# A change to a kernel

A Trainium2 kernel in raw Bass. Each change is traced through the code before it is run; then its result is given, and at the end why.

## The inputs

From the reference program:

~~~python
D_MODEL = 1024
BATCH = 1
SEQ = 256
DEPTH = 2
GRID_W = 64
CTX_LEN = 256
N_HEADS = 16
QK_NOPE = 64
QK_ROPE = 32
ROPE_FREQS = QK_ROPE // 4
V_HEAD = 64
Q_LORA = 256
KV_LORA = 128
ROPE_THETA = 10000.0
ATTN_DIM = N_HEADS * V_HEAD
SM_SCALE = (QK_NOPE + QK_ROPE) ** -0.5
Q_BLOCK = 128
F_GROUPS = 4
F_GROUP_DIM = 128
FOURIER_DIM = F_GROUPS * F_GROUP_DIM
OFF_KV = Q_LORA
OFF_KR = OFF_KV + KV_LORA
OFF_F = OFF_KR + QK_ROPE
OFF_G = OFF_F + FOURIER_DIM
IN_COLS = OFF_G + 2 * D_MODEL
D_FF = 2816
N_EXPERTS = 8
TOP_K = 2
D_FF_EXPERT = 3584
N_DENSE = (DEPTH + 1) // 2
N_MOE = DEPTH // 2
ALPHA = (2 * DEPTH) ** 0.25
BETA = (8 * DEPTH) ** -0.25
LN_EPS = 1e-6
RMS_EPS = 1e-6
kernel_name = "hybrid_mla_fnet_moe_diffusion_block"
_drawn_inputs = setup_inputs
def setup_inputs(seed: int = 0) -> dict:
    key = jax.random.key(seed)
    ks = jax.random.split(key, 32)
    def nrm(k, shape, scale):
        return jax.random.normal(k, shape, jnp.float32) * scale
    D = D_MODEL
    return {
        "x": nrm(ks[0], (BATCH, SEQ, D), 1.0),
        "c": nrm(ks[1], (BATCH, D), 1.0),
        "ctx": nrm(ks[2], (BATCH, CTX_LEN, D), 1.0),
        "c_ctx": nrm(ks[3], (D,), 1.0),
        "w_mod": nrm(ks[4], (DEPTH, D, 6 * D), 0.5 * D ** -0.5),
        "b_mod": nrm(ks[5], (DEPTH, 6 * D), 0.02),
        "w_in": nrm(ks[6], (DEPTH, D, IN_COLS), D ** -0.5),
        "g_q": 1.0 + nrm(ks[7], (DEPTH, Q_LORA), 0.02),
        "w_uq": nrm(ks[8], (DEPTH, Q_LORA, N_HEADS * (QK_NOPE + QK_ROPE)), Q_LORA ** -0.5),
        "g_kv": 1.0 + nrm(ks[9], (DEPTH, KV_LORA), 0.02),
        "w_uk": nrm(ks[10], (DEPTH, KV_LORA, N_HEADS * QK_NOPE), KV_LORA ** -0.5),
        "w_uv": nrm(ks[11], (DEPTH, KV_LORA, N_HEADS * V_HEAD), BETA * KV_LORA ** -0.5),
        "w_ao": nrm(ks[12], (DEPTH, ATTN_DIM, D), ATTN_DIM ** -0.5),
        "w_fo": nrm(ks[13], (DEPTH, FOURIER_DIM, D), BETA * FOURIER_DIM ** -0.5),
        "w_out": nrm(ks[14], (DEPTH, D, D), BETA * D ** -0.5),
        "ln1_g": 1.0 + nrm(ks[15], (DEPTH, D), 0.02),
        "ln1_b": nrm(ks[16], (DEPTH, D), 0.02),
        "ln2_g": 1.0 + nrm(ks[17], (DEPTH, D), 0.02),
        "ln2_b": nrm(ks[18], (DEPTH, D), 0.02),
        "w_ff_gate": nrm(ks[19], (N_DENSE, D, D_FF), D ** -0.5),
        "w_ff_up": nrm(ks[20], (N_DENSE, D, D_FF), BETA * D ** -0.5),
        "w_ff_down": nrm(ks[21], (N_DENSE, D_FF, D), BETA * D_FF ** -0.5),
        "w_router": nrm(ks[22], (N_MOE, D, N_EXPERTS), D ** -0.5),
        "b_router": nrm(ks[23], (N_MOE, N_EXPERTS), 0.01),
        "w_e_gate": nrm(ks[24], (N_MOE, N_EXPERTS, D, D_FF_EXPERT), D ** -0.5),
        "w_e_up": nrm(ks[25], (N_MOE, N_EXPERTS, D, D_FF_EXPERT), BETA * D ** -0.5),
        "w_e_down": nrm(ks[26], (N_MOE, N_EXPERTS, D_FF_EXPERT, D), BETA * D_FF_EXPERT ** -0.5),
    }
def setup_inputs(seed=0):
    import zlib
    import numpy as np
    out = dict(_drawn_inputs(seed))
    spreads = {}
    factors = {'ctx': 8.0,
     'c_ctx': 8.0,
     'b_mod': 8.0,
     'g_q': 8.0,
     'w_uq': 8.0,
     'g_kv': 8.0,
     'w_uk': 8.0,
     'w_uv': 6.343,
     'w_ao': 6.248,
     'b_router': 57.254}
    for name, (base, spread) in spreads.items():
        noise = np.random.default_rng([zlib.crc32(name.encode()), seed]).standard_normal(out[name].shape)
        drawn = base * np.exp(spread * noise) if base else spread * noise
        out[name] = __import__('jax').numpy.asarray(drawn.astype(out[name].dtype))
    for name, factor in factors.items():
        out[name] = (out[name] * factor).astype(out[name].dtype)
    return out
~~~

## The kernel

This version passes the check below. Parts that the changes do not touch are left out, as marked.

~~~python
from contextlib import ExitStack
import numpy as np
import concourse.bass as bass
from concourse import mybir
ALU = mybir.AluOpType
ACT = mybir.ActivationFunctionType
AX = mybir.AxisListType
F32 = mybir.dt.float32
F32R = mybir.dt.float32r
I32 = mybir.dt.int32
U32 = mybir.dt.uint32
P = 128
D = 1024
KD = D // P
SEQ = 256
# ... lines 16 to 18 left out
DEPTH = 2
HEADS = 16
NOPE = 64
# ... lines 22 to 24 left out
Q_LORA = 256
# ... lines 26 to 32 left out
D_FF = 2816
FT = D_FF // P
# ... lines 35 to 39 left out
SLOTS = 4
SLOT = 2048
HIS = 3
# ... lines 43 to 46 left out
E_SLOTS = SLOTS + 2
assert JOB_CHUNKS % E_SLOTS == 0 and JOB_CHUNKS % HIS == 0
LIGHT = {"h": P // 2, "q": P // 4}
HALVES = {c: P // m for c, m in LIGHT.items()}
# ... lines 51 to 77 left out
def job_chunks():
    order = []
# ... lines 80 to 86 left out
CHUNK_OF = {c: n for n, c in enumerate(JOB_ORDER)}
assert len(JOB_ORDER) == JOB_CHUNKS
def block_order(kinds):
    seen = {c: 0 for c in LIGHT}
    order = []
# ... lines 92 to 96 left out
def expert_plan(two):
    after = [[] for _ in range(JOB_CHUNKS)]
# ... lines 99 to 106 left out
    first = "h" if two else "q"
# ... lines 108 to 153 left out
def body_chunks(plan):
    chunks, freed = [], []
# ... lines 156 to 165 left out
    return chunks, freed
# ... lines 167 to 169 left out
RING_AT = {two: {c: n for n, c in enumerate(CHUNKS[two])} for two in PLANS}
FREED_AT = {two: {c: n for n, c in enumerate(FREED[two])} for two in PLANS}
BODY = {two: len(CHUNKS[two]) for two in PLANS}
RING = {True: 9, False: 7}
assert all(BODY[two] % RING[two] == 0 for two in PLANS) and BODY[False] == 2 * JOB_CHUNKS
TURNS = {two: 16 * BODY[two] // RING[two] for two in PLANS}
def ring_chunks(w):
    chunks = []
    def mod(l, cb):
        v = w["w_mod"][l].rearrange("(h k p) n -> h p k n", h=2, p=P)
        for h in range(2):
            chunks.append((("mod", l, cb, h), [(0, (4, 512), v[h, :, :, cb * 512:(cb + 1) * 512])]))
    def rows(name, v, k, c0, n):
        chunks.append((name, [(0, (k, n), v.rearrange("(k p) n -> p k n", p=P)[:, :, c0:c0 + n])]))
    for cb in EARLY_MOD:
        mod(0, cb)
    for l in range(DEPTH):
# ... lines 187 to 193 left out
        for g in range(4):
# ... lines 195 to 197 left out
            chunks.append((("heads", l, g), [(0, (2, 4 * QK), uq), (2 * 4 * QK, (256,), uk),
                                             (2 * 4 * QK + 256, (256,), uv)]))
        for u, (kind, jj) in enumerate(MERGE):
            src, k, c0 = {"ga": (w_in, KD, OFF_G), "gf": (w_in, KD, OFF_G + D), "ao": (w["w_ao"][l], KD, 0),
# ... lines 202 to 206 left out
        for dh in range(2):
            for kk in range(2):
                chunks.append((("out", l, dh, kk), [(0, (4, 512), v[kk, :, :, dh * 512:(dh + 1) * 512])]))
        if l == 0:
            for fp in range(FT // 2):
                rows(("fg", fp), w["w_ff_gate"][0], KD, fp * 256, 256)
                rows(("fu", fp), w["w_ff_up"][0], KD, fp * 256, 256)
                if 2 <= fp < 8:
                    mod(1, fp - 2)
            down = w["w_ff_down"][0].rearrange("(f p) n -> p f n", p=P)
            for half in (1, 0):
                for fg, n in DOWN:
                    for dh in range(2):
                        chunks.append((("fd", half, fg, dh), [(0, (n, 512), down[:, fg:fg + n, dh * 512:(dh + 1) * 512])]))
    return chunks
DOWN = [(0, FT % 4)] + [(f, 4) for f in range(FT % 4, FT, 4)]
assert FT % 4 and FT % 2 == 0
IN_ORDER = ((0, 1, 2, 3), (0, 2, 3, 1))
MERGE = [(kind, jj) for kind in ("ga", "gf", "ao", "fo") for jj in range(4)]
GATE_BLOCKS = (4, 5, 10, 11)
EARLY_MOD = (0, 2, 1, 3)
FOURIER_MOD = {1: 4, 4: 5}
MERGE_MOD = {2: 6, 4: 7, 6: 8, 8: 9, 10: 10, 12: 11}
def merged_plan(l):
    streams = (0, 1) if l == 0 else (1,)
    tiles, units = [], []
    for g in range(4):
        for pair in range(2):
            for s in streams:
                u = len(units)
                units.append((g, pair, s))
# ... lines 238 to 240 left out
    for i in range(len(tiles) + 4):
        if i < len(tiles):
            plan.append(("score", i))
        if 1 <= i <= len(tiles):
            plan.append(("norm", i - 1))
        if 2 <= i < len(tiles) + 2:
            plan.append(("turn", i - 2))
        if i >= 6 and i % 4 == 2:
            plan.append(("pv", i // 4 - 1))
        if i >= 7 and i % 4 == 3:
            plan.append(("take", i // 4 - 1))
        g, at = divmod(i, per_group)
        if g < 3:
            step = per_group // 8
            if at % step == step - 1:
                plan.append(("fill", g + 1, at // step))
    return plan, tiles, units
def build(nc, w, out):
    ctx = ExitStack()
    with ctx:
        def sem(name):
            return ctx.enter_context(nc.semaphore(name))
# ... lines 263 to 266 left out
        x_res = ctx.enter_context(nc.sbuf_tensor("x_res", [P, TT, D], F32))
        at_x = nc.sbuf_base - 4 * TT * D
        w_hi = ctx.enter_context(nc.sbuf_tensor("w_hi", [P, HIS, SLOT], F32R))
        ring = ctx.enter_context(nc.sbuf_tensor("ring", [P, SLOTS, SLOT], F32))
        h_t = ctx.enter_context(nc.sbuf_tensor("h_t", [P, KD, NTOK], F32))
        at_ht = nc.sbuf_base - 4 * KD * NTOK
        at_ring = at_ht - 4 * SLOTS * SLOT
        assert (E_SLOTS - SLOTS) * SLOT <= KD * NTOK
# ... lines 275 to 338 left out
        w_lo = over("w_lo", [P, E_SLOTS, SLOT], at_ring)
# ... lines 340 to 342 left out
        a_hi = over("a_hi", [P, 2, 4, SEQ], at_a)
        a_lo = over("a_lo", [P, 2, 4, SEQ], at_a + 4 * 2 * 4 * SEQ)
# ... lines 345 to 469 left out
        lo_dve, lo_pool = sem("lo_dve"), sem("lo_pool")
        w_used = sem("w_used")
# ... lines 472 to 524 left out
        def of_light(name):
            return {c: sem(f"{name}_{c}") for c in LIGHT}
# ... lines 527 to 532 left out
        chunks = ring_chunks(w)
        n_static = len(chunks)
        index_of = {name: n for n, (name, _) in enumerate(chunks)}
        arrive = []
        per_slot = [0] * max(RING.values())
        for n, (_, dmas) in enumerate(chunks):
# ... lines 539 to 541 left out
        splits_before = [sum(is_split[:n]) for n in range(n_static + 1)]
        n_split = splits_before[n_static]
        split_list = [n for n in range(n_static) if is_split[n]]
        q_ffn = splits_before[index_of[("fg", 0)]]
        q_end = splits_before[index_of[("in", 1, 0)]]
        def slot_view(n, c0, shape):
            size = int(np.prod(shape))
            v = ring[:, n % SLOTS, c0:c0 + size]
            return v.rearrange("p (k n) -> p k n", k=shape[0]) if len(shape) == 2 else v
# ... lines 551 to 558 left out
        def chain(tiles):
            tiles = list(tiles)
            steps = []
            for i, t in enumerate(tiles):
                steps.append(("A", t))
                if i:
                    steps.append(("B", tiles[i - 1]))
# ... lines 566 to 578 left out
        mod_at = {b: n for n, b in enumerate(mod_order)}
# ... lines 580 to 582 left out
        def _(sp):
            def load_x(t):
                src = w["ctx"][0] if t < 2 else w["x"][0]
                sp.dma_start(x_res[:, t, :], src[(t % 2) * P:(t % 2 + 1) * P, :]).then_inc(x_in[t], 16)
            sp.dma_start(small[:, :], w["small"]).then_inc(small_in, 16)
            load_x(0)
            load_x(1)
            sp.dma_start(const[:, :], w["const"]).then_inc(const_in, 16)
            load_x(2)
            load_x(3)
            def load(n):
                last = n - SLOTS
                if last >= 0 and is_split[last]:
                    sp.wait_ge(w_used, splits_before[last] + 1)
                elif last >= 0:
                    sp.wait_ge(slot_free, last - splits_before[last] + 1)
                for c0, shape, src in chunks[n][1]:
                    sp.dma_start(slot_view(n, c0, shape), src).then_inc(landed[n % SLOTS], 16)
            def load_ln(i, g, b):
                for a, v in ((0, g), (1, b)):
                    dst = ln_last[a] if i == 3 else ln_rows[:, a, :]
                    sp.dma_start(dst, v.partition_broadcast(P)).then_inc(ln_in, 16)
            for n in range(n_static):
                if n == index_of[("in", 0, 0)]:
                    sp.dma_start(bmod[:, :], w["b_mod"].rearrange("l (c n) -> (l c) n", n=512)).then_inc(bmod_in, 16)
                for l in range(DEPTH):
                    if n == index_of[("out", l, 0, 0)]:
                        sp.wait_ge(g_mm, 32 * l + 24)
                        load_ln(2 * l, w["ln1_g"][l], w["ln1_b"][l])
                if n == index_of[("fd", 1, 0, 0)]:
                    sp.wait_ge(x_new, 4)
                    load_ln(1, w["ln2_g"][0], w["ln2_b"][0])
                load(n)
            def pair_body(two, g, twos, total):
                base, _ = in_body(sp, two, g, twos)
                at = {"e": g, **{c: slot_at(light_at(two, c, g, twos, total)) for c in (("h", "q") if two else ("q",))}}
                src = {c: w["experts"][bass.ds(sp.value_load(job_ei[0:1, bass.ds(s, 1)], min_val=0, max_val=NE - 1), 1)]
                       for c, s in at.items()}
                for n, (c, i) in enumerate(CHUNKS[two]):
                    slot = n % RING[two]
                    if n >= RING[two]:
                        sp.wait_ge(w_used, base + (n_split + FREED_AT[two][CHUNKS[two][n - RING[two]]] + 1))
                    else:
                        left = min(BODY[k] - FREED_AT[k][CHUNKS[k][n - RING[k]]] - 1 for k in PLANS)
                        sp.wait_ge(w_used, base + (n_split - left))
                    sp.dma_start(e_slot[slot], src[c][0, i]).then_inc(landed[slot], 16)
            sp.wait_ge(y_mm, 8 + 4)
            sp.dma_start(route_c, w["route"]).then_inc(route_in, 16)
            sp.dma_start(b_rout, w["b_router"][0].partition_broadcast(P)).then_inc(route_in, 16)
            sp.wait_ge(x_new, norms_before[4])
            load_ln(3, w["ln2_g"][1], w["ln2_b"][1])
            sp.wait_ge(slot_free, n_static - n_split)
            sp.wait_ge(w_used, n_split)
            sp.wait_ge(r_mm, 2)
            twos, ones, total = job_counts(sp)
            with sp.Fori(0, twos) as g:
                pair_body(True, g, twos, total)
            with sp.Fori(0, ones) as i:
                pair_body(False, sp.snap(i + twos), twos, total)
            for t in range(2):
                sp.wait_ge(x_new, norms_before[4] + t + 1)
                sp.dma_start(out[0, t * P:(t + 1) * P, :], x_res[:, 2 + t, :]).then_inc(out_done, 16)
            sp.wait_ge(out_done, 32)
        @block.tensor
        def _(pe):
            pending = []
            def mm(o, lhs, rhs, start, stop, sig=None, free=None, **kw):
                ins = pe.matmul(o, lhs, rhs, start=start, stop=stop, **kw)
                if free is not None:
                    pending.append(free)
                if sig is not None:
                    ins.then_inc(sig, 1)
                elif pending:
                    ins.then_inc(pending.pop(0), 1)
                return ins
            def mm3(o, lhs, rhs, start, stop, sig=None, free=None, **kw):
                mm(o, lhs[0], rhs[0], start, False, **kw)
                mm(o, lhs[0], rhs[1], False, False, **kw)
                mm(o, lhs[1], rhs[0], False, stop, sig=sig, free=free, **kw)
            def parts(q, slot, shape):
                size = int(np.prod(shape))
                return [v[:, i, 0:size].rearrange("p (k n) -> p k n", k=shape[0])
                        for v, i in ((w_hi, q % HIS), (w_lo, slot))]
            def split_chunk(name, shape):
                q = splits_before[index_of[name]]
                pe.wait_ge(lo_dve, q + 1)
                pe.wait_ge(lo_pool, q + 1)
                return parts(q, index_of[name] % SLOTS, shape)
            def arrived(name):
                n = index_of[name]
                pe.wait_ge(landed[n % SLOTS], arrive[n])
                return n
            def mod_block(b):
                l, cb = b
                n = mod_at[b]
                if n >= 1:
                    pe.wait_ge(mod_copied, n)
                for h in range(2):
                    v = slot_view(arrived(("mod", l, cb, h)), 0, (4, 512))
                    for k in range(4):
                        end = h == 1 and k == 3 and cb not in GATE_BLOCKS
                        mm(psum[32 * k:32 * k + 32, 4, :], c_act[:, 4 * h + k, :], v[:, k, :],
                           start=(h == 0), stop=(h == 1 and (k > 0 or cb not in GATE_BLOCKS)),
                           sig=mod_acc if end else None, free=slot_free if k == 3 else None, skip_group_check=True)
# ... lines 687 to 706 left out
            def turn_first(t):
# ... lines 708 to 711 left out
                for half in range(2):
                    for k in range(4):
                        ins = pe.transpose(psum[:, FIRST_BANK[t] + half, k * P:(k + 1) * P],
                                           xn_first[:, t, (4 * half + k) * P:(4 * half + k + 1) * P], ident)
                    ins.then_inc(xn_turned[half], 1)
            def turn_tile(use, i, t):
                n = tiles_before[use] + i
                pe.wait_ge(xn_ready, n + 1)
                for half in range(2):
                    if n >= 1:
                        reader = ht_act if half == 0 or (use == 1 and i >= 1) else ht_dve
# ... lines 723 to 726 left out
                    ins.then_inc(xn_turned[half], 1)
# ... lines 728 to 730 left out
            def project_latents():
                pe.wait_ge(ht_act, tiles_before[2] + 2)
                pe.wait_ge(ht_dve, tiles_before[2] + 2)
                for i in range(6):
# ... lines 735 to 738 left out
                    for k in range(KD):
                        last = k == KD - 1
                        mm(psum[:, 4 + i % 2, CTX:NTOK], v[:, k, c0:c0 + P], h_t[:, k, CTX:NTOK],
                           start=(k == 0), stop=last, sig=in_mm if last else None,
                           free=slot_free if last and i % 2 else None)
            def project_keys():
# ... lines 745 to 747 left out
                for i, (c0, part0, m) in enumerate(((0, 0, P), (P, 64, ROPE))):
                    pe.wait_ge(f1_act, 8 + 1 + i)
                    for k in range(KD):
                        last = k == KD - 1
                        mm(psum[part0:part0 + m, i, :], v[:, k, c0:c0 + m], h_t[:, k, :], start=(k == 0), stop=last,
                           sig=in_mm if last else None, free=slot_free if last and i else None)
            def input_projection(l):
# ... lines 755 to 758 left out
                for i, (ch, c0, part0, full) in enumerate(groups):
                    name = ("in", l, ch)
                    shape = (KD, 160 if ch == 1 else 256)
# ... lines 762 to 769 left out
                    for k in range(KD):
                        last = k == KD - 1
                        mm(psum[part0:part0 + m, i % 4, a:NTOK], v[:, k, c0:c0 + m], h_t[:, k, a:NTOK],
                           start=(k == 0), stop=last, sig=in_mm if last else None,
                           free=slot_free if last and i in (1, 3, 5, 7) else None)
# ... lines 775 to 784 left out
            def first(l, n):
# ... lines 786 to 835 left out
            def attention(l):
# ... lines 837 to 840 left out
                def fill(g, i):
# ... lines 842 to 867 left out
                    else:
                        for kt in range(2):
                            t = 2 * (i - 6) + kt
                            mm(psum[:, b, kt * 256:(kt + 1) * 256], lat_kv[:, t * P:(t + 1) * P], uv,
                               start=True, stop=True, sig=fill_mm if kt == 1 else None,
                               free=slot_free if i == 7 and kt == 1 else None)
                def score(c):
                    u, g, h, _, s, qt = tiles[c]
# ... lines 876 to 915 left out
            def merge(l):
# ... lines 917 to 919 left out
                for u, (kind, jj) in enumerate(MERGE):
# ... lines 921 to 926 left out
                    for i in range(2):
# ... lines 928 to 932 left out
                        for k in range(kn):
# ... lines 934 to 942 left out
                            last = k == kn - 1
                            mm3(psum[:, n % 4, a:NTOK], [y[:, k, i * P:(i + 1) * P] for y in v], x,
                                start=(k == 0), stop=last, sig=g_mm if last else None,
                                free=w_used if last and i == 1 else None)
# ... lines 947 to 950 left out
            def output_projection(l):
                pe.wait_ge(mod_done, mod_at[(l, 11)] + 1)
                for dh in range(2):
                    for kk in range(2):
                        v = split_chunk(("out", l, dh, kk), (4, 512))
# ... lines 956 to 958 left out
                        for i, t in enumerate(range(t0[l], TT)):
                            cols = slice(t * P, (t + 1) * P)
                            for k in range(4):
                                last = kk == 1 and k == 3
                                kc = 4 * kk + k
                                mm3(psum[:, 4 - 4 * dh + i, :], (m_hi[:, kc, cols], m_lo[:, kc, cols]),
                                    [x[:, k, :] for x in v], start=(kk == 0 and k == 0), stop=last,
                                    sig=y_mm if last else None, free=w_used if t == TT - 1 and k == 3 else None)
            def dense_mixer():
                pe.wait_ge(ht_act, tiles_before[2])
                pe.wait_ge(ht_dve, tiles_before[2])
                for fp in range(FT // 2):
                    for m, kind in enumerate(("fg", "fu")):
                        v = split_chunk((kind, fp), (KD, 256))
                        for i in range(2):
                            if fp >= 1:
                                pe.wait_ge(fa_done, 2 * fp - 1 + i)
                            for k in range(KD):
                                last = k == KD - 1
                                mm3(psum[:, 2 * m + i, :], [x[:, k, i * P:(i + 1) * P] for x in v],
                                    (h_hi[:, k, :], h_lo[:, k, :]), start=(k == 0), stop=last,
                                    sig=(fg_mm, fu_mm)[m] if last else None, free=w_used if last and i == 1 else None)
# ... lines 981 to 983 left out
                        mod_block((1, fp - 2))
                for hx, half in enumerate((1, 0)):
                    for i, (fg, n) in enumerate(DOWN):
                        g = len(DOWN) * hx + i
                        if g == 0:
                            pe.wait_ge(mod_done, mod_at[(1, 5)] + 1)
                        pe.wait_ge(as_hi, g + 1)
                        pe.wait_ge(as_lo, g + 1)
                        for dh in range(2):
                            v = split_chunk(("fd", half, fg, dh), (n, 512))
                            order = [(f, t) for f in range(n) for t in range(2)]
                            if i == len(DOWN) - 1:
                                order = [(f, t) for t in range(2) for f in range(n)]
                            for f, t in order:
                                end = fg + f == FT - 1
                                cols = slice(t * P, (t + 1) * P)
                                mm3(psum[:, ff_bank(2 * half + t, dh), :],
                                    (a_hi[:, g % 2, f, cols], a_lo[:, g % 2, f, cols]), [x[:, f, :] for x in v],
                                    start=(fg + f == 0), stop=end, sig=fd_mm if end else None,
                                    free=w_used if (f, t) == order[-1] else None)
                            if half == 0 and i == 4:
                                turn_tile(2, dh, 2 + dh)
            def router():
                pe.wait_ge(ht_act, tiles_before[4])
                pe.wait_ge(ht_dve, tiles_before[4])
                for t in range(2):
                    for k in range(KD):
                        mm(psum[:, t, 0:NE], h_t[:, k, CTX + t * P:CTX + (t + 1) * P], w_router[:, k, :],
# ... lines 1012 to 1024 left out
            def scatter(n, bank, two):
                t, dh = divmod(n, 2)
                cols = slice(dh * 512, (dh + 1) * 512)
                rows = slice(dh * SECOND, (dh + 1) * SECOND)
                mm(psum[:, bank, :], sel_slot[:, t, :], y_hi[:, cols], start=True, stop=False)
                mm(psum[:, bank, :], sel_slot[:, t, :], y_lo[:, cols], start=False, stop=not two,
# ... lines 1031 to 1033 left out
            def spread(c, n, banks):
                t, dh = divmod(n, 2)
                m = LIGHT[c]
                for i, bank in enumerate(banks):
# ... lines 1038 to 1041 left out
            def pair_body(two, g, twos, total):
                base, turns = in_body(pe, two, g, twos)
                j42, j7 = g * JOB_CHUNKS, g * NFC
                ring = RING_AT[two]
                def arrived_at(c, i):
                    n = ring[(c, i)]
                    slot = n % RING[two]
                    pe.wait_ge(landed[slot], turns + (per_slot[slot] + 16 * (n // RING[two] + 1)))
                    return slot
                def slot_of(t):
                    return ring[("e", t)] % RING[two]
                def second(t):
                    kind, fc, h = JOB_ORDER[t]
                    slot = arrived_at("e", t)
# ... lines 1056 to 1096 left out
                def high(t):
# ... lines 1098 to 1112 left out
                    for i, (o, x, at, start, _) in enumerate(todo):
                        last = i == len(todo) - 1
# ... lines 1115 to 1117 left out
                def low_part(t):
                    pe.wait_ge(lo_dve, j42 + (n_split + t + 1))
                    pe.wait_ge(lo_pool, j42 + (n_split + t + 1))
                    todo = list(products(t))
                    for i, (o, x, at, _, stop) in enumerate(todo):
                        last = i == len(todo) - 1
                        mm(o, x[0], lo_slot[slot_of(t)][:, at], start=False, stop=stop,
                           sig=w_used if last else None, skip_group_check=True)
                def light(c, kind, b):
# ... lines 1127 to 1129 left out
                    for h in range(2):
                        slot = arrived_at(c, CHUNK_OF[(kind, b, h)])
                        if kind == "down":
                            v = e_slot[slot].rearrange("p (f n) -> p f n", f=2)
                            per = wide // P
                            cols = D // tiles
# ... lines 1136 to 1152 left out
                first = "h" if two else "q"
                for step in PLANS[two]:
# ... lines 1155 to 1173 left out
                    elif op == "spread":
                        _, c, n = step
# ... lines 1176 to 1204 left out
                    elif op == "turn_lsel":
# ... lines 1206 to 1208 left out
                        else:
                            pe.wait_ge(l_st_ok[first], g + 1)
# ... lines 1211 to 1213 left out
                    elif op == "lgate":
                        _, c, b = step
# ... lines 1216 to 1226 left out
                    elif op == "lup":
                        _, c, b = step
                        light(c, "up", b)
                    elif op == "lturn":
                        _, c, b = step
# ... lines 1232 to 1235 left out
                    elif op == "ldown":
                        _, c, b = step
# ... lines 1238 to 1315 left out
        def _(act):
# ... lines 1317 to 1331 left out
            def split_hi(q):
                n = split_list[q]
                act.wait_ge(landed[n % SLOTS], arrive[n])
                if q >= HIS:
                    act.wait_ge(w_used, q - HIS + 1)
                size = sum(int(np.prod(shape)) for _, shape, _ in chunks[n][1])
                act.activation(w_hi[:, q % HIS, 0:size], ring[:, n % SLOTS, 0:size], ACT.Copy).then_inc(hi_ok, 1)
# ... lines 1339 to 1384 left out
            def modulate_first(half):
                act.wait_ge(mod_done, 2 * half + 2)
# ... lines 1387 to 1423 left out
            for l in range(DEPTH):
# ... lines 1425 to 1493 left out
                def turned(c):
                    u, g, _, h, s, qt = tiles[c]
# ... lines 1496 to 1520 left out
                for u, (kind, jj) in enumerate(MERGE):
# ... lines 1522 to 1538 left out
                    split_hi(q_m + u + HIS)
                split_hi(q_out + 3)
                if l == 0:
                    split_hi(q_ffn)
                    split_hi(q_ffn + 1)
                norm_chain(2 * l + 1)
                if l == 0:
                    split_hi(q_ffn + 2)
                    for fp in range(FT // 2):
# ... lines 1548 to 1553 left out
                            mod_copy((1, fp - 2))
                        split_hi(q_ffn + 2 * fp + 3)
                        if 2 * fp + 4 < FT + HIS - 1:
                            split_hi(q_ffn + 2 * fp + 4)
                    q_down = q_ffn + FT
                    def down_hi(g):
                        fg, n = DOWN[g % len(DOWN)]
                        c0 = SEQ if g < len(DOWN) else 0
                        if g >= 2:
                            act.wait_ge(w_used, q_down + 2 * (g - 1))
                        act.wait_ge(fa_done, fg + n)
                        act.activation(a_hi[:, g % 2, 0:n, :], a_t[:, fg:fg + n, c0:c0 + SEQ], ACT.Copy).then_inc(as_hi, 1)
                    act.wait_ge(fu_mm, FT)
                    down_hi(0)
                    for g in range(2 * len(DOWN)):
                        for q in (q_down + 2 * g, q_down + 2 * g + 1):
                            if q + 2 < q_end:
                                split_hi(q + 2)
                        if g + 1 < 2 * len(DOWN):
                            down_hi(g + 1)
                        i = g - len(DOWN)
                        n = stats_before[2]
                        if i in (1, 2):
                            std(n + i - 1)
                        elif i == 3:
                            std(n + 2)
                            std(n + 3)
                        elif i in (4, 5):
                            modulate(1, 1, i - 2, tiles_before[2] + i - 4)
# ... lines 1583 to 1587 left out
            for c in LIGHT:
                m, wide = LIGHT[c], D // HALVES[c]
# ... lines 1590 to 1612 left out
            def pair_body(two, g):
                base, turns = in_body(act, two, g, twos)
                j42, j7 = g * JOB_CHUNKS, g * NFC
                def split_hi_of(t):
                    n = RING_AT[two][("e", t)]
                    slot = n % RING[two]
                    act.wait_ge(landed[slot], turns + (per_slot[slot] + 16 * (n // RING[two] + 1)))
                    act.wait_ge(hi_used, j42 + (t + 2))
                    act.activation(w_hi[:, (n_split + t) % HIS, :], e_slot[slot], ACT.Copy).then_inc(hi_ok, 1)
                split_hi_of(0)
                outputs_hi(g)
                for step in PLANS[two]:
# ... lines 1625 to 1628 left out
                    elif op == "sig":
                        fc = step[1]
                        act.wait_ge(w_used, used(two, base, "e", "gate", fc))
# ... lines 1632 to 1650 left out
                    elif op == "lup":
                        _, c, b = step
                        wide = 512 // HALVES[c]
                        act.wait_ge(w_used, used(two, base, c, "up", b))
                        act.activation(l_sig[:, 0:wide], psum[:, 7, 0:wide], ACT.Sigmoid).then_inc(l_sig_ok[c], 1)
                    elif op == "lturn":
                        _, c, b = step
# ... lines 1658 to 1672 left out
        def _(dve):
# ... lines 1674 to 1700 left out
                dve.tensor_scalar(dst, src, ln_mv[:, n % 4, 0:1], ln_rstd[:, n % 4:n % 4 + 1],
                                  ALU.subtract, ALU.mult).then_inc(sig, 1)
            def low(dst, src, hi):
                return dve.tensor_tensor(dst, src, hi.bitcast(F32), ALU.subtract)
            def split_lo(q):
                n = split_list[q]
                dve.wait_ge(hi_ok, q + 1)
                size = sum(int(np.prod(shape)) for _, shape, _ in chunks[n][1])
                m = size * 3 // 4
                low(w_lo[:, n % SLOTS, 0:m], ring[:, n % SLOTS, 0:m], w_hi[:, q % HIS, 0:m]).then_inc(lo_dve, 1)
            def modulate(l, which, t, n):
                dve.wait_ge(xn_turned[1], n + 1)
                s, m = t // 2, 2 * (which - 1)
                if (l, which) == (0, 2):
                    cols = slice(t * P, (t + 1) * P)
                    dve.wait_ge(ht_act, n + 1)
                    low(h_lo[:, :, cols], h_mod[:, :, :].rearrange("p a (k n) -> p (a k) n", k=4), h_hi[:, :, cols])\
                        .then_inc(ht_dve, 1)
                    return
# ... lines 1720 to 1746 left out
            def residual(t, dh, y, gate):
                cols = slice(dh * 512, (dh + 1) * 512)
                link(dve.tensor_tensor(reg_r[:, dh, :], y, gate[:, t // 2, cols], ALU.mult))
                link(dve.scalar_tensor_tensor(out=x_res[:, t, cols], in0=x_res[:, t, cols], scalar=ALPHA,
# ... lines 1751 to 1782 left out
            def modulate_first(half):
                dve.wait_ge(mod_done, 2 * half + 2)
# ... lines 1785 to 1803 left out
            for l in range(DEPTH):
# ... lines 1805 to 1907 left out
                for u, (kind, jj) in enumerate(MERGE):
# ... lines 1909 to 1917 left out
                    if u < len(O_PARTS):
                        k0, k1 = O_PARTS[u]
                        dve.wait_ge(ohi_ok, 3 * l + u + 1)
                        low(o_lo[:, k0:k1, a:NTOK], attn_t[:, k0:k1, a:NTOK], o_hi[u][:, :, a:NTOK])\
                            .then_inc(olo_ok, 1)
                    if u == 8:
                        dve.wait_ge(fhi_ok, l + 1)
                        low(f_lo[:, :, a:NTOK], four_t[:, :, a:NTOK], f_hi[:, :, a:NTOK]).then_inc(flo_ok, 1)
# ... lines 1926 to 1929 left out
                    split_lo(q_m + u + HIS)
                split_lo(q_out + 3)
                if l == 0:
                    split_lo(q_ffn)
                    split_lo(q_ffn + 1)
# ... lines 1935 to 1942 left out
                if l == 0:
                    split_lo(q_ffn + 2)
                    for fp in range(FT // 2):
# ... lines 1946 to 1954 left out
                        split_lo(q_ffn + 2 * fp + 3)
                        if 2 * fp + 4 < FT + HIS - 1:
                            split_lo(q_ffn + 2 * fp + 4)
                    q_down = q_ffn + FT
                    def down_lo(g):
                        fg, n = DOWN[g % len(DOWN)]
                        c0 = SEQ if g < len(DOWN) else 0
                        dve.wait_ge(as_hi, g + 1)
                        low(a_lo[:, g % 2, 0:n, :], a_t[:, fg:fg + n, c0:c0 + SEQ], a_hi[:, g % 2, 0:n, :]).then_inc(as_lo, 1)
                    down_lo(0)
                    for g in range(2 * len(DOWN)):
                        for q in (q_down + 2 * g, q_down + 2 * g + 1):
                            if q + 2 < q_end:
                                split_lo(q + 2)
                        if g + 1 < 2 * len(DOWN):
                            down_lo(g + 1)
                        i = g - len(DOWN)
                        n = stats_before[2]
                        if i == 0:
                            add_dense(2)
                        elif i == 1:
                            norm_a(2, 2, 0, n)
                            add_half(3, 0)
                        elif i == 2:
                            add_half(3, 1)
# ... lines 1980 to 2061 left out
            def gathered(two, i):
# ... lines 2063 to 2079 left out
                low(lo[0], xg_mod[:, 0, :], hi[0]).then_inc(xg_dve, 1)
# ... lines 2081 to 2088 left out
            def outputs_lo(base, i):
                dve.wait_ge(w_used, base + n_split)
# ... lines 2091 to 2093 left out
                for dh in range(2):
                    dve.wait_ge(yhi_ok, 2 * i + (dh + 1))
                    cols = slice(dh * 512, (dh + 1) * 512)
                    low(y_lo[:, cols], psum[:, 4 + dh, :], y_hi[:, cols]).then_inc(y_dve, 1)
            def pair_body(two, g, i=None):
                base, _ = in_body(dve, two, g, twos)
                j42, j7 = g * JOB_CHUNKS, g * NFC
                def split_lo_of(t):
                    slot = RING_AT[two][("e", t)] % RING[two]
# ... lines 2103 to 2105 left out
                    low(lo_slot[slot][:, 0:LO_DVE], e_slot[slot][:, 0:LO_DVE], w_hi[:, (n_split + t) % HIS, 0:LO_DVE])\
                        .then_inc(lo_dve, 1)
# ... lines 2108 to 2117 left out
                for step in PLANS[two]:
# ... lines 2119 to 2129 left out
                    elif op == "spread":
                        _, c, n = step
# ... lines 2132 to 2168 left out
                    elif op == "act":
                        fc = step[1]
                        dve.wait_ge(e_tmp_ok, j7 + (fc + 1))
                        dve.wait_ge(w_used, used(two, base, "e", "up", fc))
# ... lines 2173 to 2180 left out
                    elif op == "lup":
                        _, c, b = step
# ... lines 2183 to 2189 left out
                    elif op == "ldown":
                        _, c, b = step
                        cols = D // HALVES[c]
                        dve.wait_ge(w_used, used(two, base, c, "down", b))
                        if b == 0:
                            ins = dve.tensor_copy(y_l[c], psum[:, 7, 0:cols])
                        else:
                            ins = dve.tensor_tensor(y_l[c], y_l[c], psum[:, 7, 0:cols], ALU.add)
# ... lines 2198 to 2215 left out
            for n in range(4):
# ... lines 2217 to 2222 left out
                if n % 2 == 0:
                    continue
# ... lines 2225 to 2236 left out
                dve.scalar_tensor_tensor(out=src, in0=z_sb[:, t, :], scalar=ln_rstd[:, k % 4:k % 4 + 1],
                                         in1=ln_last[1], op0=ALU.mult, op1=ALU.add).then_inc(x_new, 1)
        @block.gpsimd
        def _(pool):
            def split_lo(q):
                n = split_list[q]
                pool.wait_ge(hi_ok, q + 1)
                size = sum(int(np.prod(shape)) for _, shape, _ in chunks[n][1])
                a = size * 3 // 4
                pool.tensor_tensor(w_lo[:, n % SLOTS, a:size], ring[:, n % SLOTS, a:size],
                                   w_hi[:, q % HIS, a:size].bitcast(F32), ALU.subtract).then_inc(lo_pool, 1)
            for l in range(DEPTH):
                a = q0[l]
                pool.wait_ge(kr_sum, l + 1)
                for h in range(4):
                    ins = pool.tensor_copy(k_t[64:96, 1, h, :], k_rope[64:96, :])
                ins.then_inc(kr_copied, 1)
                plan, tiles, att = plans[l]
                q_m = splits_before[index_of[("ga", l, 0)]]
                for step in plan:
# ... lines 2257 to 2263 left out
                    elif step[0] == "norm":
# ... lines 2265 to 2269 left out
                        if len(tiles) - c in (9, 5, 1):
                            split_lo(q_m + 2 - (len(tiles) - c) // 4)
                for u, (kind, jj) in enumerate(MERGE):
# ... lines 2273 to 2277 left out
                    split_lo(q_m + u + HIS)
                split_lo(q_m + len(MERGE) + 3)
                if l == 0:
                    split_lo(q_ffn)
                    split_lo(q_ffn + 1)
                    for q in range(q_ffn + 2, q_end):
                        split_lo(q)
            twos, ones, total = job_counts(pool)
            def lows(two, g):
                for t in range(JOB_CHUNKS):
                    slot = RING_AT[two][("e", t)] % RING[two]
# ... lines 2289 to 2291 left out
                    pool.tensor_tensor(lo_slot[slot][:, LO_DVE:SLOT], e_slot[slot][:, LO_DVE:SLOT],
                                       w_hi[:, (n_split + t) % HIS, LO_DVE:SLOT].bitcast(F32), ALU.subtract)\
                        .then_inc(lo_pool, 1)
# ... lines 2295 to 2298 left out
def constants():
# ... lines 2300 to 2317 left out
    for m in range(P):
        first = m // nf % 2 == 0
# ... lines 2320 to 2340 left out
def query_weights(w_uq):
    v = w_uq.reshape(DEPTH, Q_LORA, 4, 4, QK)
    parts = [v[..., NOPE:].reshape(DEPTH, Q_LORA, 4, -1), v[..., :NOPE].reshape(DEPTH, Q_LORA, 4, -1)]
# ... lines 2344 to 2372 left out
~~~

## The check

Each version is built for the chip and then run in the instruction-level simulator with its race detector on. The run must end, and the outputs must be finite and agree with the reference within bounds. A version can fail by a data race, a semaphore race, a deadlock, NaN or inf, wrong values, a read of memory that it has not written, or a refusal by the build. The simulator fills memory that was never written with NaN and refuses most reads of bytes that still belong to an earlier tile.

## Change 1, to the kernel above

~~~diff
--- before.py
+++ after.py
@@ -593,7 +593,8 @@
             def load(n):
                 last = n - SLOTS
                 if last >= 0 and is_split[last]:
-                    sp.wait_ge(w_used, splits_before[last] + 1)
+                    sp.wait_ge(lo_dve, splits_before[last] + 1)
+                    sp.wait_ge(lo_pool, splits_before[last] + 1)
                 elif last >= 0:
                     sp.wait_ge(slot_free, last - splits_before[last] + 1)
                 for c0, shape, src in chunks[n][1]:
@@ -659,15 +660,15 @@
                 mm(o, lhs[0], rhs[0], start, False, **kw)
                 mm(o, lhs[0], rhs[1], False, False, **kw)
                 mm(o, lhs[1], rhs[0], False, stop, sig=sig, free=free, **kw)
-            def parts(q, slot, shape):
+            def parts(q, shape):
                 size = int(np.prod(shape))
                 return [v[:, i, 0:size].rearrange("p (k n) -> p k n", k=shape[0])
-                        for v, i in ((w_hi, q % HIS), (w_lo, slot))]
+                        for v, i in ((w_hi, q % HIS), (w_lo, q % HIS))]
             def split_chunk(name, shape):
                 q = splits_before[index_of[name]]
                 pe.wait_ge(lo_dve, q + 1)
                 pe.wait_ge(lo_pool, q + 1)
-                return parts(q, index_of[name] % SLOTS, shape)
+                return parts(q, shape)
             def arrived(name):
                 n = index_of[name]
                 pe.wait_ge(landed[n % SLOTS], arrive[n])
@@ -1707,7 +1708,7 @@
                 dve.wait_ge(hi_ok, q + 1)
                 size = sum(int(np.prod(shape)) for _, shape, _ in chunks[n][1])
                 m = size * 3 // 4
-                low(w_lo[:, n % SLOTS, 0:m], ring[:, n % SLOTS, 0:m], w_hi[:, q % HIS, 0:m]).then_inc(lo_dve, 1)
+                low(w_lo[:, q % HIS, 0:m], ring[:, n % SLOTS, 0:m], w_hi[:, q % HIS, 0:m]).then_inc(lo_dve, 1)
             def modulate(l, which, t, n):
                 dve.wait_ge(xn_turned[1], n + 1)
                 s, m = t // 2, 2 * (which - 1)
@@ -2243,7 +2244,7 @@
                 pool.wait_ge(hi_ok, q + 1)
                 size = sum(int(np.prod(shape)) for _, shape, _ in chunks[n][1])
                 a = size * 3 // 4
-                pool.tensor_tensor(w_lo[:, n % SLOTS, a:size], ring[:, n % SLOTS, a:size],
+                pool.tensor_tensor(w_lo[:, q % HIS, a:size], ring[:, n % SLOTS, a:size],
                                    w_hi[:, q % HIS, a:size].bitcast(F32), ALU.subtract).then_inc(lo_pool, 1)
             for l in range(DEPTH):
                 a = q0[l]
~~~

### Trace

1. The hunks in the diff's order.
   - `load(n)` on SP: the wait before refilling the ring slot of a split chunk changes from `w_used >= splits_before[last] + 1` to `lo_dve` and `lo_pool` at the same count. Touched: `ring[:, n % SLOTS]`, DMA.
   - `parts` on the tensor engine: the low half is now `w_lo[:, q % HIS]` (3 indices) where it was `w_lo[:, n % SLOTS]` (4).
   - `split_chunk`: passes no slot; its waits on `lo_dve` and `lo_pool` stay at `q + 1`.
   - Vector `split_lo`: destination `w_lo[:, q % HIS, 0:m]`, source still `ring[:, n % SLOTS, 0:m]`.
   - Pool `split_lo`: the same for `a:size`.

   Neither the declaration of `w_lo` nor the allocations are altered.

2. Where does `w_lo` live? `w_lo = over("w_lo", [P, E_SLOTS, SLOT], at_ring)`. `ring` is allocated as `[P, SLOTS, SLOT]` F32, 4 x 2048 x 4 = 32768 bytes per partition, and `h_t` follows it at once. After `h_t`, `at_ht = nc.sbuf_base - 4 * KD * NTOK` and `at_ring = at_ht - 4 * SLOTS * SLOT`. So `at_ring` is the first byte of `ring`. Slots 0 to 3 of `w_lo` are slots 0 to 3 of `ring`; slots 4 and 5 run on into `h_t`, which is what `assert (E_SLOTS - SLOTS) * SLOT <= KD * NTOK` is for. In the version before the change, `split_lo` subtracted in place and the low half took over the bytes of its own chunk.

3. Do the other uses of the indices agree? Reader and both writers now use `q % HIS`, and `w_hi` used it already, so each name is written before it is read. The slot range 0 to 2 lies inside the 6 of the view, so nothing is out of bounds and `h_t` is not touched. Operands keep their engines and memory: SBUF on vector and Pool, SBUF weights on the tensor engine. This closes for legality.

4. Is the write of `w_lo[:, q % 3]` ordered behind the matmuls of chunk `q - 3`, which read the same low slot? Both `split_lo` wait `hi_ok >= q + 1`, and `split_hi(q)` waits `w_used >= q - HIS + 1` first. For q = 5 that is `w_used >= 3`, so chunks 0, 1 and 2 are used up. This reuse closes on `act.wait_ge(w_used, q - HIS + 1)`.

5. Is slot `q % 3` of the low view free of other ring data? Take the dense down projection, a run of consecutive chunks without mod chunks. `DOWN` has (0, 2) and five groups of 4, so 6 groups x 2 halves x 2 column halves = 24 chunks. The split count goes: 16 merge chunks and 4 output chunks (q 0 to 19), 22 gate and up chunks (20 to 41), then 42 to 65. The line that fills `is_split` is left out, but `q_ffn + FT` and the printed loop ranges give these counts.

   Over that run n and q both step by one, with ring slot `n % 4` and low slot `q % 3`. Twelve consecutive chunks pass through every pairing of the two, so at most 3 of 12 agree whatever the starting offset. In the other 9 the vector and Pool engines write low values over a ring slot that belongs to another chunk, either waiting to be split or being filled by DMA. For q = 42 the low slot is 0, for 43 it is 1, for 44 it is 2, for 45 it is 0 again, while the ring passes through four slots.

6. Could some wait still order those writes against the DMA? `split_lo(q)` on the vector engine waits only on `hi_ok`. That stands for the landing of chunk n and the use of chunk `q - 3`, and says nothing about the next load into another ring slot. The load into ring slot s waits only for the low split of the previous chunk in s. Vector write and DMA write can meet in one slot with nothing between them.

7. Is the relaxed SP wait harmless on its own? The load of `n + 4` goes after `lo_dve` and `lo_pool` reach q + 1, with q the split index of chunk n. By step 4 that implies `w_used >= q - 2`, so the matmuls of chunk `q - 3` are done. In the down projection, from q = 44 on, nothing implies that those of `q - 2`, `q - 1` and `q` are done. Their low halves lie in low slots `(q-2) % 3`, `(q-1) % 3` and `q % 3`, which are 0, 1 and 2 in some order. Load `n + 4` writes ring slot `n % 4`. If that is 0, 1 or 2, it is the very slot of one of these three low halves.

   Worked case: q = 44, low slots of 42, 43 and 44 are 0, 1 and 2. A refill of ring slot 1 may overwrite the low half of chunk 43 while `mm(o, lhs[0], rhs[1], ...)` still reads it. The tensor engine waits on `lo_dve` and `lo_pool` before that read, as SP does before the DMA, and neither waits for the other. The removed `w_used` wait was the order. Even a chunk with `n % 4 == q % 3` is hit: SP refills its slot as soon as the in-place subtraction is done.

   The Trainium skill's page on the architecture calls unsynced concurrent access to the same memory a real hazard, since the engines are independent and meet only through semaphores. SP's DMA and the matmul here have none between them.

8. Does it begin earlier than the down projection? The merge chunks of layer 0 are q 0 to 15, with their first lows issued during attention at the tile counts `(9, 5, 1)`. Their exact n depends on left-out lines. The argument of step 7 holds for any split run; the first layer's output chunks, q 16 to 19, sit in four consecutive ring slots and already meet it.

9. Might a deadlock or a semaphore race come first? SP now waits for events earlier than before: low splits need landing, the high split and `w_used` of `q - 3`, and the tensor engine's matmuls still signal `w_used`. No wait was made later, so no cycle appears. `landed[n % SLOTS]` gets its next increments only after the low split of n, which follows ACT's wait on `arrive[n]`; that order goes through `hi_ok`. `lo_dve` has vector increments only and `lo_pool` Pool ones only. These close.

10. Would wrong values be reported instead? On a chip, overwritten chunks would also spoil the product: ACT could take a high half from a slot holding another chunk's low values. NaN is not implied, since the overwriting bytes are finite weights. The race detector runs, though, and the unordered pairs of steps 6 and 7 do not depend on timing.

11. Weighing. The change treats `w_lo` as a buffer of its own with three slots, while `at_ring` still lays it over `ring`. The first fault to be met is an unordered access to the ring's bytes: SP's DMA write against matmul reads of `w_lo`, or the vector and Pool writes against DMA and ACT's reads. On a chip, wrong values are the consequence behind it. The forecast is a data race.

Verdict before the run: it fails with a data race (chance of passing: 2 in 100).

### Result

The version failed with a data race.

~~~text
RaceCondition: Single-core race (core 0)
READ(w_lo_49) without proper synchronization with prior op WRITE(ring) that updates landed0 to 144, but this READ only waited on landed0 >= 128. The prior op is SDMA packets on HWDGE queue of SP (qSPDynamicHW) engines 0,1,2,3,4,5,6,7,8,9,10,11,12,13,14,15 (#39 on engine 0).
Prior Instruction I-143 :  SP DMACopy wait:S[lo_pool]>=1 out=[dt.float32@ring_set:[[8192, 128], [512, 4], [1, 512]]] in=[dt.float32@in_w_mod_set+3148800:[[6144, 128], [786432, 4], [1, 512]]] queue=qSPDynamicHW mode=Copy oob_is_err=True cce_op=AluOpType.bypass single_packet=False ant_dge_precooked=True  update:S[landed0]+=16
Current Instruction I-3524 :  PE Matmult out=[dt.float32@psum_set:[[4096, 128], [1, 512]]] in=[dt.float32r@g_hi_55_set:[[4096, 128], [1, 512]], dt.float32r@w_lo_49_set:[[12288, 128], [1, 128]]] start_tensor_calc=False stop_tensor_calc=False tile_size=(128, 128) tile_position=(0, 0) 
~~~

## Why change 1 failed

Another version passed the same check. Against the failing version (the hunks that bear on the fault; 5 others are left out):

~~~diff
--- before.py
+++ after.py
@@ -593,8 +599,7 @@
             def load(n):
                 last = n - SLOTS
                 if last >= 0 and is_split[last]:
-                    sp.wait_ge(lo_dve, splits_before[last] + 1)
-                    sp.wait_ge(lo_pool, splits_before[last] + 1)
+                    sp.wait_ge(w_used, splits_before[last] + 1)
                 elif last >= 0:
                     sp.wait_ge(slot_free, last - splits_before[last] + 1)
                 for c0, shape, src in chunks[n][1]:
@@ -660,15 +665,15 @@
                 mm(o, lhs[0], rhs[0], start, False, **kw)
                 mm(o, lhs[0], rhs[1], False, False, **kw)
                 mm(o, lhs[1], rhs[0], False, stop, sig=sig, free=free, **kw)
-            def parts(q, shape):
+            def parts(q, slot, shape):
                 size = int(np.prod(shape))
                 return [v[:, i, 0:size].rearrange("p (k n) -> p k n", k=shape[0])
-                        for v, i in ((w_hi, q % HIS), (w_lo, q % HIS))]
+                        for v, i in ((w_hi, q % HIS), (w_lo, slot))]
             def split_chunk(name, shape):
                 q = splits_before[index_of[name]]
                 pe.wait_ge(lo_dve, q + 1)
                 pe.wait_ge(lo_pool, q + 1)
-                return parts(q, shape)
+                return parts(q, index_of[name] % SLOTS, shape)
             def arrived(name):
                 n = index_of[name]
                 pe.wait_ge(landed[n % SLOTS], arrive[n])
@@ -1708,7 +1716,7 @@
                 dve.wait_ge(hi_ok, q + 1)
                 size = sum(int(np.prod(shape)) for _, shape, _ in chunks[n][1])
                 m = size * 3 // 4
-                low(w_lo[:, q % HIS, 0:m], ring[:, n % SLOTS, 0:m], w_hi[:, q % HIS, 0:m]).then_inc(lo_dve, 1)
+                low(w_lo[:, n % SLOTS, 0:m], ring[:, n % SLOTS, 0:m], w_hi[:, q % HIS, 0:m]).then_inc(lo_dve, 1)
             def modulate(l, which, t, n):
                 dve.wait_ge(xn_turned[1], n + 1)
                 s, m = t // 2, 2 * (which - 1)
@@ -2244,7 +2253,7 @@
                 pool.wait_ge(hi_ok, q + 1)
                 size = sum(int(np.prod(shape)) for _, shape, _ in chunks[n][1])
                 a = size * 3 // 4
-                pool.tensor_tensor(w_lo[:, q % HIS, a:size], ring[:, n % SLOTS, a:size],
+                pool.tensor_tensor(w_lo[:, n % SLOTS, a:size], ring[:, n % SLOTS, a:size],
                                    w_hi[:, q % HIS, a:size].bitcast(F32), ALU.subtract).then_inc(lo_pool, 1)
             for l in range(DEPTH):
                 a = q0[l]
~~~

`w_lo = over("w_lo", [P, E_SLOTS, SLOT], at_ring)` starts on the first byte of `ring`, so each of the `w_lo` slots 0 to 3 is the same-numbered ring slot.

The quoted DMA waits `S[lo_pool]>=1`, so its `last` is the chunk with split index 0, ("ga", 0, 0). Its source offset 3148800 is row 512, column 3072 at pitch 6144: ("mod", 0, 6, 1). It refills slot 0, raising `landed0` to 144. The change lets it start once chunk 0's low half has been written, because `load` no longer waits for `w_used`. The matmul reading that half waits on `lo_dve` and `lo_pool` too, so nothing orders the two; it had seen `landed0` at 128 only. The read of `w_lo_49` is printed without an offset, as is the write to slot 0 of `ring`, while `in_w_mod` is printed with one; so the read starts at slot 0, which holds chunk 0's low half.

The repair's `sp.wait_ge(w_used, splits_before[last] + 1)` removes this, since `w_used` comes from the last matmul reading the chunk or from a later one. The return to `n % SLOTS` in `parts` and both `split_lo` puts each low half back over its own chunk, so that wait covers it. This is a cure, not a silencing.

The rule is in the code (the overlay and the waits), with the message's pair; a chip could be harmed too, as the Trainium skill's architecture page calls unsynced concurrent access a real hazard (not run).

The trace in hindsight. The forecast was right. Step 2 placed `w_lo` over `ring`, and step 7 decided it: "SP refills its slot as soon as the in-place subtraction is done" describes the reported pair. 

Step 7's worked case with q = 44 rested on an unprinted ring offset; step 8 said that the merge chunks' n depended on left-out lines. The message settles that doubt: the race is met already at split index 0, ("ga", 0, 0), where `q % HIS` and the ring slot (`landed0`) are both 0.

Step 6's second fault, low writes landing in another chunk's slot, is not in the passing version, which writes `n % SLOTS`; the run did not test it separately.

To carry over. When a change relaxes a refill wait or re-indexes a view, look up where the view is allocated: if it overlays the buffer being refilled, the refill must be ordered behind the last reader of the overlaid data, not only behind its writer.
